# A change to a kernel

A Trainium2 kernel in raw Bass. Each change is traced through the code before it is run; then its result is given, and at the end why.

## The inputs

From the reference program:

~~~python
D_MODEL = 1024
BATCH = 1
SEQ = 256
DEPTH = 2
CTX_LEN = 256
GRID_W = 64
N_EVEN = (DEPTH + 1) // 2
N_ODD = DEPTH // 2
EPS = 1e-6
CONV_W = 3
SSD_HEADS = 8
SSD_HEAD_DIM = 64
SSD_INNER = SSD_HEADS * SSD_HEAD_DIM
SSD_GROUPS = 2
SSD_STATE = 64
SSD_CHUNK = 128
SSD_CONV_DIM = SSD_INNER + 2 * SSD_GROUPS * SSD_STATE
ATT_Q_HEADS = 8
ATT_KV_HEADS = 2
ATT_HEAD_DIM = 64
ATT_BLOCK = 128
WINDOW = 128
ROPE_THETA = 10000.0
ML_HEADS = 8
ML_QK_DIM = 64
ML_V_DIM = 128
ML_CHUNK = 128
ML_INNER = ML_HEADS * ML_V_DIM
ML_QKV = 2 * ML_HEADS * ML_QK_DIM + ML_INNER
N_EXPERTS = 16
N_GROUPS = 4
TOPK_GROUP = 1
TOP_K = 2
D_EXPERT = 512
EVEN_SIZES = (SSD_INNER, SSD_CONV_DIM, 2 * SSD_HEADS, ATT_Q_HEADS * ATT_HEAD_DIM, ATT_KV_HEADS * ATT_HEAD_DIM, ATT_KV_HEADS * ATT_HEAD_DIM)
EVEN_IN = sum(EVEN_SIZES)
EVEN_MIX = SSD_INNER + ATT_Q_HEADS * ATT_HEAD_DIM
ODD_SIZES = (ML_QKV, ML_INNER, 2 * ML_HEADS, 2 * ML_HEADS)
ODD_IN = sum(ODD_SIZES)
~~~

The reference program's inputs, by name, type and shape:

~~~text
x: float32 [1, 256, 1024]
c: float32 [1, 1024]
ctx: float32 [1, 256, 1024]
c_ctx: float32 [1024]
router_w: float32 [1024, 16]
router_b: float32 [16]
norm_mix: float32 [2, 1024]
norm_ffn: float32 [2, 1024]
w_mod: float32 [2, 1024, 6144]
b_mod: float32 [2, 6144]
ev_w_in: float32 [1, 1024, 2064]
ev_conv_w: float32 [1, 3, 768]
ev_conv_b: float32 [1, 768]
ev_dt_bias: float32 [1, 2, 8]
ev_a_log: float32 [1, 2, 8]
ev_d_skip: float32 [1, 8]
ev_ssd_norm: float32 [1, 512]
ev_q_norm: float32 [1, 64]
ev_k_norm: float32 [1, 64]
ev_sink: float32 [1, 8]
ev_w_out: float32 [1, 1024, 1024]
od_w_in: float32 [1, 1024, 3104]
od_conv_w: float32 [1, 3, 2048]
od_conv_b: float32 [1, 2048]
od_igate_b: float32 [1, 2, 8]
od_fgate_b: float32 [1, 2, 8]
od_head_norm: float32 [1, 1024]
od_w_out: float32 [1, 1024, 1024]
moe_w1: float32 [2, 16, 1024, 512]
moe_w3: float32 [2, 16, 1024, 512]
moe_w2: float32 [2, 16, 512, 1024]
~~~

## The kernel

This version passes the check below. Parts that the changes do not touch are left out, as marked.

~~~python
import concourse.bass as bass
from concourse import mybir
from concourse.alu_op_type import AluOpType as ALU
import numpy as np
F32 = mybir.dt.float32
BF16 = mybir.dt.bfloat16
U32 = mybir.dt.uint32
ACT = mybir.ActivationFunctionType
AX = mybir.AxisListType
P = 128
D = 1024
KD = D // P
NT = 4
TOK = NT * P
STREAM = 256
# ... lines 16 to 21 stand in the diff
XBC = 768
EV_DT, EV_Q, EV_K = 1280, 1296, 1808
QKV = 768
# ... lines 25 to 31 left out
RMAX = TOK // P
# ... lines 33 to 41 left out
def hybrid_program(nc, x, c, ctx, c_ctx, router_w, router_b, norm_mix, norm_ffn, w_mod, b_mod,
# ... lines 43 to 47 left out
    def S(name):
        if name not in sems:
            sems[name] = nc.alloc_semaphore(name)
        return sems[name]
# ... lines 52 to 62 left out
    cb = sb("cb", [P, const_b.shape[1]], BF16)
# ... lines 64 to 91 left out
    ident = cf[:, 0:P]
# ... lines 93 to 99 left out
    listadd = cf[:, 596:602]
    identb = cb[:, 0:P]
    onesb = cb[:, P:2 * P]
# ... lines 103 to 108 stand in the diff
    AREA = room - 64
    arena = sb("arena", [P, AREA])
    def view(at, shape, dt=F32):
        n = int(np.prod(shape))
        assert at + n <= AREA, (at + n, AREA)
        v = arena[:, at:at + n]
        names = "abcd"[:len(shape)]
        if len(shape) == 1:
            return v
        return v.rearrange(f"p ({' '.join(names)}) -> p {' '.join(names)}", **dict(zip(names, shape)))
    hT = view(0, [KD, TOK])
    htok = view(4096, [NT, D])
    raw = view(4096, [6, 2, STREAM + 2])
    xbcT = view(8192, [6, TOK])
# ... lines 123 to 127 left out
    sq = view(19968, [4, TOK])
    tq = view(22016, [4, TOK])
# ... lines 130 to 138 left out
    gtmp = view(4096 + 3200, [TOK])
# ... lines 140 to 142 left out
    qT = view(4096, [4, TOK])
    kT2 = view(6144, [2, TOK])
    kdup = view(7168, [NT, 4, 64])
    ptb = [view(16384 + 2048 * i, [4, 2, 2, P]) for i in range(2)]
    pbuf = [view(20480 + 512 * i, [TOK]) for i in range(3)]
    att = view(23296, [4, NT * H])
    slot1 = view(8192, [512]).bitcast(BF16).rearrange("p (j t s) -> p j t s", j=2, t=NT)
    tokat = view(8704, [192]).bitcast(BF16).rearrange("p (j t a e) -> p j t a e", j=2, t=NT, a=3)
    hdram = [nc.dram_tensor(f"hdram{l}", [n, D], F32, kind="Internal").ap() for l, n in enumerate((TOK, STREAM))]
    ydram = [nc.dram_tensor(f"ydram{l}", [2 * n, D], F32, kind="Internal").ap() for l, n in enumerate((TOK, STREAM))]
    table = [[nc.dram_tensor(f"table{l}{a}", [NCOL * P, 1], U32, kind="Internal").ap() for a in "xy"] for l in range(2)]
    psum = nc.alloc_psum_tensor("psum", [P, 8, 512], F32)
    def bank(b, n=512):
        return psum[:, b, 0:n]
# ... lines 157 to 197 left out
    pe_more, act_more, dve_more, pool_more, sp_more = (counter() for _ in range(5))
    pe, act, dve, pool, sp = nc.tensor, nc.scalar, nc.vector, nc.gpsimd, nc.sync
    def dve_step(ins):
        ins.then_inc(S("dve_step"), 1)
        dve.wait_ge(*dve_more("dve_step"))
# ... lines 203 to 205 left out
    def pool_step(ins):
        ins.then_inc(S("pool_step"), 1)
        pool.wait_ge(*pool_more("pool_step"))
# ... lines 209 to 249 left out
    def pe_setup():
        pe.wait_ge(S("first_params"), 16 * len(FIRST_PARAMS))
        pe.transpose(psum[:, 0, 0:16], rc[0:16, :], ident[0:16, 0:16]).then_inc(S("cols_full"), 1)
# ... lines 253 to 364 left out
    def act_evac_ht(l, which, tiles, k):
        act.wait_ge(*act_more("ht_full", 1 if k == 0 else 2))
        for dst, src, a, b in ht_halves(l, which, tiles, k):
            last = act.activation(dst, src, ACT.Identity, bias=b, scale=a)
        last.then_inc(S("ht_act"), 1)
# ... lines 370 to 378 left out
    def dve_norm_rows(l, which, tiles):
        dve.wait_ge(S("acol_ready"), ACOL_AFTER[l, which])
        for k in range(1, KD, 2):
            dve.wait_ge(*dve_more("ht_full", 2))
            for dst, src, a, b in ht_halves(l, which, tiles, k):
                last = dve.tensor_scalar(dst, src, a, b, ALU.mult, ALU.add)
            last.then_inc(S("ht_dve"), 1)
# ... lines 386 to 402 left out
    def pe_in_even():
        done, at = [], None
        for i, (kind, b, who) in enumerate(IN_EVEN):
# ... lines 406 to 410 left out
            if pos != at:
                weights_here(pos)
                at = pos
# ... lines 414 to 428 left out
    def act_in_even(*kinds):
        for i, (kind, b, who) in enumerate(IN_EVEN):
# ... lines 431 to 433 left out
            src = bank(i % 6)
# ... lines 435 to 447 left out
    def dve_conv(dst, src, wcol, bcol):
        dst = dst.rearrange("p (s n) -> p s n", s=src.shape[1])
        dve_step(dve.tensor_scalar(dst, src[:, :, 0:STREAM], wcol(0), bcol, ALU.mult, ALU.add))
        dve_step(dve.scalar_tensor_tensor(dst, src[:, :, 1:STREAM + 1], wcol(1), dst, ALU.mult, ALU.add))
        dve.scalar_tensor_tensor(dst, src[:, :, 2:STREAM + 2], wcol(2), dst, ALU.mult, ALU.add
                                 ).then_inc(S("conv_ready"), 1)
    def dve_in_even():
        for side in (0, STREAM + 1):
# ... lines 456 to 463 left out
        dve_step(dve.tensor_scalar(sq[0:H, 0, :], psum[0:H, 0, :], rowpar[0:H, 0:1], None, ALU.add))
        dve.tensor_scalar(sq[DIR1:ROWS, 0, :], psum[DIR1:ROWS, 0, :], rowpar[DIR1:ROWS, 0:1], None, ALU.add
                          ).then_inc(S("in_dve"), 1)
    qn = view(16384, [10, 64])
    def dve_qk_norm():
# ... lines 469 to 475 left out
        for t in range(NT):
            qk = qk_of(t)
            dve_step(dve.tensor_tensor(qk, qk, stat2[:, 1, 10 * t:10 * t + 10].unsqueeze(2).broadcast_to([P, 10, 64]), ALU.mult))
            dve_step(dve.tensor_tensor(qk, qk, qkw[:], ALU.mult))
            if lat(t):
# ... lines 481 to 484 left out
                dve_step(dve.tensor_tensor(qn, qn, sinb[:, t - 2, :].unsqueeze(1).broadcast_to([P, 10, 64]), ALU.mult))
                dve_step(dve.tensor_tensor(qk, qk, cosb[:, t - 2, :].unsqueeze(1).broadcast_to([P, 10, 64]), ALU.mult))
# ... lines 487 to 496 left out
    def dve_log1p_end(e, w, d, t):
# ... lines 498 to 501 left out
        dve_step(dve.scalar_tensor_tensor(d, d, 0.0, e, ALU.is_equal, ALU.mult))
# ... lines 503 to 509 left out
    def rows(a, q):
        return a[0:ROWS, q, :]
    def dve_true_order(dst, src, nq):
        dve_step(dve.tensor_copy(dst[0:DIR1, 0:nq, :], src[0:DIR1, 0:nq, :]))
        for q in range(nq):
            last = dve.tensor_copy(dst[DIR1:ROWS, q, :].rearrange("p (s n) -> p s n", s=2),
# ... lines 516 to 521 stand in the diff
        x0, e, w, d_ = (rows(sq, q) for q in range(4))
        dve.wait_ge(S("in_dve"), 1)
        dve_log1p_abs(x0, e)
# ... lines 525 to 529 left out
            dve_step(dve.tensor_tensor_scan(x0[:, P * st:P * st + P], ones[0:ROWS, :], e[:, P * st:P * st + P],
                                            0.0, ALU.mult, ALU.add))
        dve.tensor_copy(TOT, x0.rearrange("p (s n) -> p s n", s=4)[:, :, P - 1]).then_inc(S("row_dve"), 1)
# ... lines 533 to 538 stand in the diff
    def act_ssd_rows():
        x0, e, w, d_ = (rows(sq, q) for q in range(4))
        act_log1p_exp(e)
# ... lines 542 to 547 left out
    def pe_ssd_prepare():
        pe.wait_ge(*pe_more("conv_done", 6))
        for t in range(NT):
            for b in range(4):
                mm = pe.transpose(psum[:, t, P * b:P * b + P], xbcT[:, b, P * t:P * t + P], ident)
            mm.then_inc(S("pre_full"), 1)
        for t in range(NT):
            mm = pe.transpose(psum[:, 4, P * t:P * t + P], xbcT[:, 4, P * t:P * t + P], ident)
# ... lines 556 to 565 left out
        for t in range(NT):
            for q in range(4):
                mm = pe.transpose(psum[:, 1 + t // 2, 160 * (t % 2) + ROWS * q:160 * (t % 2) + ROWS * (q + 1)],
# ... lines 569 to 575 stand in the diff
        act.wait_ge(S("qk_normed"), 1)
        for t in range(NT):
            act.wait_ge(*act_more("pre_full"))
# ... lines 579 to 581 left out
    def dve_ssd_prepare():
# ... lines 583 to 596 left out
        dve_step(dve.tensor_tensor(ysum.rearrange("p t (h n) -> p t h n", h=H), xs.rearrange("p t (h n) -> p t h n", h=H),
                          brd[:, 0:8].unsqueeze(1).unsqueeze(3).broadcast_to([P, NT, H, 64]), ALU.mult))
    SSD_ITER = [(st, d) for st in range(4) for d in range(2)]
    def colq(t, q, d):
        return cq[:, t, q, DIR1 * d:DIR1 * d + H].unsqueeze(2).broadcast_to([P, H, 64])
    def heads(v):
        return v.rearrange("p (h n) -> p h n", h=H)
    SSD_MODS = [1] * 8
    SSD_MOD0 = [FIRST + sum(SSD_MODS[:i]) for i in range(8)]
    OUT_MOD = FIRST + sum(SSD_MODS)
    ATT = [(t, h) for t in range(NT) for h in range(H)]
# ... lines 608 to 614 stand in the diff
                pe.wait_ge(S("state_done"), i - 1)
# ... lines 616 to 621 stand in the diff
                    pe.wait_ge(S("state_done"), i)
                pe.matmul(bank(4), btok[:, t, :], xdd[i % 2], start=True, stop=True).then_inc(S("state_full"), 1)
            for g in range(2):
                if i:
# ... lines 626 to 634 stand in the diff
            if SSD_MODS[i] > 1:
                pe_mod_rows(SSD_MOD0[i] + 1)
# ... lines 637 to 642 stand in the diff
                    mm = pe.matmul(psum[:, 2, 64 * hh:64 * hh + 64], wts[g][:, h, :], xdt[i % 2][:, 64 * hh:64 * hh + 64],
                                   start=True, stop=True)
            mm.then_inc(S("ydiag_full"), 1)
            if SSD_MODS[i] > 1:
                pe_mod_cols(SSD_MOD0[i] + 1)
    def pool_ssd():
        pool.wait_ge(S("ssd_prepared"), 1)
        for i, (st, d) in enumerate(SSD_ITER):
            t = tile_of(st, d)
            if i >= 2:
                pool.wait_ge(*pool_more("ydiag_full"))
            pool_step(pool.tensor_tensor(heads(xdd[i % 2]), heads(xs[:, t, :]), colq(t, 3, d), ALU.mult))
# ... lines 655 to 662 left out
    def dve_ssd():
        for i, (st, d) in enumerate(SSD_ITER):
# ... lines 665 to 670 left out
            if st < 3:
                dve.wait_ge(*dve_more("state_full"))
                for g in range(2):
                    a = slice(64 * g, 64 * g + 64)
                    v = sbd[d][a, 256 * g:256 * g + 256]
                    col = DIR1 * d + 4 * g
                    dve_step(dve.tensor_tensor(v.rearrange("p (h n) -> p h n", h=4), v.rearrange("p (h n) -> p h n", h=4),
                                               eb[a, st, col:col + 4].unsqueeze(2).broadcast_to([64, 4, 64]), ALU.mult))
                    last = dve.tensor_tensor(v, v, psum[a, 4, 256 * g:256 * g + 256], ALU.add)
                    dve_step(last) if g == 0 else last.then_inc(S("state_done"), 1)
            for g in range(2):
# ... lines 682 to 684 left out
                dve.tensor_tensor(wts[g], bank(g).rearrange("p (h n) -> p h n", h=4),
                                  cq[:, t, 0, DIR1 * d + 4 * g:DIR1 * d + 4 * g + 4].unsqueeze(2).broadcast_to([P, 4, P]),
                                  ALU.subtract).then_inc(S("arg_ready"), 1)
            for g in range(2):
                dve.wait_ge(*dve_more("exp_ready"))
                dve.tensor_tensor(wts[g], wts[g], cbT[:, g, t, :].unsqueeze(1).broadcast_to([P, 4, P]), ALU.mult
# ... lines 691 to 729 left out
    def dve_att_prepare():
        dve.wait_ge(S("cat_full"), NT)
        for g in range(2):
            last = dve.tensor_copy(kdup[:, :, 2 * g:2 * g + 2, :],
                                   qkv[:, :, 512 + 64 * g:576 + 64 * g].unsqueeze(2).broadcast_to([P, NT, 2, 64]))
            dve_step(last) if g == 0 else last.then_inc(S("qk_ready"), 1)
# ... lines 736 to 846 left out
    def pe_grow(l, which, streams):
# ... lines 848 to 857 left out
        for _ in range(2):
            pe.wait_ge(*pe_more("grow_done"))
    def act_grow(streams, rows):
        for s in streams:
            for half in range(2):
                act.wait_ge(*act_more("grow_full"))
                act.activation(rows[s][:, 512 * half:512 * half + 512], bank(6 + half), ACT.Copy).then_inc(S("grow_done"), 1)
# ... lines 865 to 891 left out
    def pool_out(tiles):
        n = 0
        for half in range(2):
            for t in tiles:
                pool.wait_ge(*pool_more("out_done"))
# ... lines 897 to 899 left out
        pool.wait_ge(*pool_more("res_added", n))
    rawo = view(4096, [4, 2, STREAM + 2])
    accv = view(6160, [4, TOK])
    qTo = view(8208, [4, STREAM])
    kTo = view(9232, [4, TOK])
    ktok = view(11280, [NT, 512])
    vaug = view(13328, [NT, H, VA])
    og = view(17456, [2, D])
    sqo = view(19504, [5, TOK])
    tqo = view(22064, [5, TOK])
    tmpo = view(24624, [TOK])
    hacc = view(4096, [2, D])
    qk = view(6144, [2, H, P])
# ... lines 913 to 918 left out
    coq = rt[:, 0:NT * 3 * ROWS].rearrange("p (t q r) -> p t q r", t=NT, q=3)
    spb = rt[:, 480:600].rearrange("p (s r) -> p s r", s=3)
    dgo = rt[:, 600:720].rearrange("p (s r) -> p s r", s=3)
# ... lines 922 to 927 stand in the diff
    IN_ODD = [("q", b) for b in range(4)] + [("k", b) for b in range(4)] + [("v", b) for b in range(8)]
    def pe_in_odd():
        w = slot(OD0, 32)
# ... lines 931 to 933 left out
        def transposes(j):
# ... lines 935 to 939 left out
            src = kTo[:, b, :] if kind == "k" else accv[:, j % 4, :]
            for t in range(NT):
                mm = pe.transpose(psum[:, bk, P * t:P * t + P], src[:, P * t:P * t + P], ident)
            mm.then_inc(S("tok_full"), 1)
        at = None
        for j, (kind, b) in enumerate(IN_ODD):
# ... lines 946 to 951 left out
            if pos != at:
                weights_here(pos)
                at = pos
            w = slot(pos, 512)
            tok = slice(STREAM, TOK) if kind == "q" else slice(0, TOK)
# ... lines 957 to 976 left out
    def act_in_odd():
        act_log1p_exp(rows(sqo, 2))
# ... lines 979 to 985 left out
        for j, (kind, b) in enumerate(IN_ODD):
            if j == 1:
                act_log1p_ln(rows(sqo, 3))
# ... lines 989 to 994 left out
            if kind == "q":
                act.activation(rawo[:, j % 4, 1, 1:STREAM + 1], bank(bk, STREAM), ACT.Copy).then_inc(S("raw_ready"), 1)
# ... lines 997 to 1006 left out
    def dve_in_odd():
        dve_step(dve.memset(sqo[0:ROWS, :, :], 0.0))
        for side in (0, STREAM + 1):
            last = dve.memset(rawo[:, :, :, side:side + 1], 0.0)
            dve_step(last) if side == 0 else last.then_inc(S("raw_cleared"), 1)
# ... lines 1012 to 1018 left out
        dve_log1p_abs(rows(sqo, 1), rows(sqo, 2))
        def tok(j):
            kind, b = IN_ODD[j]
            dve.wait_ge(*dve_more("tok_full"))
            src = bank(4 + j % 2).rearrange("p (t n) -> p t n", t=NT)
            dst = ktok[:, :, P * b:P * b + P] if kind == "k" else vaug[:, :, b, 0:DV]
            dve.tensor_copy(dst, src).then_inc(S("tok_done"), 1)
        for j, (kind, b) in enumerate(IN_ODD):
# ... lines 1027 to 1038 left out
            if j == 0:
                dve_log1p_sum(rows(sqo, 2), rows(sqo, 3), rows(sqo, 4), tmpo[0:ROWS, :])
# ... lines 1041 to 1048 left out
    def dve_od_rows():
        v, f, e3, w4, d5 = (rows(sqo, q) for q in range(5))
        dve_log1p_end(e3, w4, d5, tmpo[0:ROWS, :])
        dve_step(dve.scalar_tensor_tensor(f, f, 0.0, w4, ALU.min, ALU.subtract))
# ... lines 1053 to 1056 left out
        dve_step(dve.tensor_tensor(v, v, b, ALU.subtract))
# ... lines 1058 to 1063 left out
        for st in range(3):
            a = slice(st, st + 1)
            dve_step(dve.tensor_tensor(T1[:, a], BL[:, a], MIN[:, a], ALU.add))
            dve_step(dve.tensor_tensor(MIN[:, st + 1:st + 2], T1[:, a], CML[:, a], ALU.max))
        dve_step(dve.tensor_tensor(SPA[:, 0:3], T1[:, 0:3], MIN[:, 1:4], ALU.subtract))
        dve_step(dve.tensor_tensor(DEL[:, 0:3], BL[:, 0:3], MIN[:, 1:4], ALU.subtract))
        lt = slice(STREAM, TOK)
# ... lines 1071 to 1074 left out
        dve_step(dve.tensor_tensor(b[:, lt], b[:, lt], w4[:, lt], ALU.subtract))
        dve_step(dve.tensor_tensor(d5[:, lt], d5[:, lt], w4[:, lt], ALU.subtract))
        dve_step(dve.memset(f[:, 3 * P:], 0.0))
        for q in (b, w4, d5):
            last = dve.memset(q[:, 0:STREAM], 0.0)
            dve_step(last) if q is not d5 else last.then_inc(S("row_dve"), 1)
# ... lines 1081 to 1086 stand in the diff
    def act_od_rows():
        v, f, b, w4, d5 = (rows(sqo, q) for q in range(5))
        act.wait_ge(*act_more("row_dve"))
        for st in range(3):
            a = slice(P * st, P * st + P)
# ... lines 1092 to 1095 left out
    def pe_ml_prepare():
        pe.wait_ge(*pe_more("tq_ready"))
        for t in range(NT):
            for j, q in enumerate((0, 1, 3)):
                mm = pe.transpose(psum[:, t // 2, 120 * (t % 2) + ROWS * j:120 * (t % 2) + ROWS * (j + 1)],
# ... lines 1101 to 1107 stand in the diff
        for n in range(4):
            t, odd = n // 2, n % 2
            for h in range(4):
                hh = 2 * h + odd
                a = 64 * odd
                mm = pe.matmul(psum[:, 3 + n, P * h:P * h + P], kTo[a:a + 64, hh // 2, STREAM + P * t:STREAM + P * t + P],
                               qTo[a:a + 64, hh // 2, P * t:P * t + P], start=True, stop=True)
            mm.then_inc(S("pre_full"), 1)
    def dve_ml_prepare():
# ... lines 1117 to 1123 left out
        for lo in range(2):
            a = slice(64 * lo, 64 * lo + 64)
            for d in range(2):
                dve_step(dve.tensor_copy(spb2[a, :, 4 * d:4 * d + 4], spb[a, :, DIR1 * d + lo:DIR1 * d + H:2]))
        for n in range(4):
            dve.wait_ge(*dve_more("pre_full"))
            last = dve.tensor_scalar(qk[:, n // 2].rearrange("p (h o) n -> p o h n", o=2)[:, n % 2],
                                     bank(3 + n).rearrange("p (h n) -> p h n", h=4), 0.125, None, ALU.mult)
            dve_step(last) if n < 3 else last.then_inc(S("ml_prepared"), 1)
# ... lines 1133 to 1135 left out
    def pe_ml():
        def decays(n):
            st, d = SSD_ITER[4 + n]
            t = tile_of(st, d)
            if n:
# ... lines 1141 to 1161 stand in the diff
            t = tile_of(st, d)
            if st >= 2:
                n = i - 4
# ... lines 1165 to 1181 left out
            if st < 3:
# ... lines 1183 to 1187 left out
                for b in range(4):
                    for lo in range(2):
                        mm = pe.matmul(sprod(i, b)[64 * lo:64 * lo + 64], ktil[:, P * b + 64 * lo:P * b + 64 * lo + 64],
                                       vaug[:, t, 2 * b + lo, :], start=True, stop=True)
                mm.then_inc(S("sprod_full"), 1)
                n_state += 1
    NUM_BANKS = [(0, slice(0, 5, 2)), (1, slice(6, 7, 2)), (2, slice(1, 6, 2)), (3, slice(7, 8, 2))]
    def dve_ml():
        def keys(st, d):
            t = tile_of(st, d)
            dve.scalar_tensor_tensor(heads(ktil), heads(ktok[:, t, :]), 0.125,
                                     coq[:, t, 1, DIR1 * d:DIR1 * d + H].unsqueeze(2).broadcast_to([P, H, 64]),
                                     ALU.mult, ALU.mult).then_inc(S("ktil_ready"), 1)
        def weights(n):
# ... lines 1202 to 1206 left out
            for g in range(2):
                dve.wait_ge(*dve_more("dec_full"))
                dve.tensor_tensor(wto[n % 2][g], bank(4 + g).rearrange("p (h n) -> p h n", h=4),
                                  coq[:, t, 0, DIR1 * d + 4 * g:DIR1 * d + 4 * g + 4].unsqueeze(2).broadcast_to([P, 4, P]),
# ... lines 1211 to 1213 left out
        for i, (st, d) in enumerate(SSD_ITER):
            t = tile_of(st, d)
            if st >= 2:
# ... lines 1217 to 1236 left out
                for b, hs in NUM_BANKS:
                    nh = len(range(*hs.indices(H)))
                    last = dve.tensor_tensor(dst.rearrange("p (h n) -> p h n", h=H)[:, hs],
                                             bank(b, nh * VA).rearrange("p (h n) -> p h n", h=nh)[:, :, 0:DV],
                                             den[:, 0, hs].unsqueeze(2).broadcast_to([P, nh, DV]), ALU.mult)
                    dve_step(last) if b < 3 else last.then_inc(S("num_done"), 1)
# ... lines 1243 to 1245 left out
            if st < 3:
# ... lines 1247 to 1249 left out
                for b in range(4):
                    v = state[d][:, b, :]
                    last = dve.scalar_tensor_tensor(v, v, spb2[:, st, 4 * d + b:4 * d + b + 1], sprod(i, b), ALU.mult, ALU.add)
                    dve_step(last) if b != 3 else last.then_inc(S("sstate_done"), 1)
# ... lines 1254 to 1293 left out
    NOWHERE = 1e6
# ... lines 1295 to 1334 left out
    def act_router(l, tiles):
# ... lines 1336 to 1350 left out
        act.activation(lrow[:, 5, :].rearrange("p (h n) -> p h n", h=2),
                       psum[0:3 * E, 7, 0:HALF].unsqueeze(1).broadcast_to([3 * E, 2, HALF]), ACT.Copy).then_inc(S("lrow_ready"), 1)
# ... lines 1353 to 1358 left out
    def dve_router(l, tiles):
# ... lines 1360 to 1392 left out
        gsel4, eq4 = (a.rearrange("p t g -> p (t g)").unsqueeze(2).broadcast_to([P, 4 * n, 4]) for a in (gsel, eq))
# ... lines 1394 to 1399 left out
        for j, oh in enumerate((oh1, oh2)):
            dve_step(dve.tensor_tensor(t16, bc(eiota.unsqueeze(1), n, E), oh, ALU.mult))
            dve_step(dve.tensor_reduce(e1[:, :, j:j + 1], t16, AX.X, ALU.add))
            dve_step(dve.tensor_tensor(tokat[:, j, 0:n], oh.unsqueeze(2).broadcast_to([P, n, 3, E]),
                                       tokparts[:, j, 0:n].unsqueeze(3).broadcast_to([P, n, 3, E]), ALU.mult))
        dve.wait_ge(*dve_more("pos_full"))
        pos = psum[:, 6, 0:E * n].rearrange("p (t e) -> p t e", t=n)
        for j, oh in enumerate((oh1, oh2)):
            dve_step(dve.tensor_tensor(t16, pos, oh, ALU.mult))
            dve_step(dve.tensor_reduce(p1[:, :, j:j + 1], t16, AX.X, ALU.add))
            dve.tensor_tensor(slot1[:, j, 0:n, :], bc(iotab.unsqueeze(1), n, P), bc(p1[:, :, j:j + 1], n, P), ALU.is_equal
# ... lines 1411 to 1416 left out
        dve.tensor_copy(lrow[:, 0:4, :].rearrange("p g (a i) -> p g a i", a=4),
                        psum[0:3 * E, 7, 0:P].rearrange("p (g i) -> p g i", g=4).unsqueeze(2).broadcast_to([3 * E, 4, 4, 32])
                        ).then_inc(S("lrow_ready"), 1)
        for bk, g0, g1 in ((3, 0, 4), (2, 4, 6)):
# ... lines 1421 to 1423 left out
            dve_step(dve.tensor_scalar(fix, lists, 0.0, NOWHERE, ALU.is_equal, ALU.mult))
            dve_step(dve.tensor_tensor(fix, fix, listadd[:, g0:g1].unsqueeze(2).broadcast_to([P, g1 - g0, E]), ALU.add))
# ... lines 1426 to 1448 left out
    def pool_table(l, tiles):
# ... lines 1450 to 1454 left out
                                            ).then_inc(S(f"scattered{l}"), 16)
        pool.wait_ge(S(f"scattered{l}"), 64 * n)
# ... lines 1457 to 1467 stand in the diff
    xq = [view(1024 * i, [D]) for i in range(NX)]
    xT = [view(3072 + 1024 * i, [KD, P]) for i in range(2)]
# ... lines 1470 to 1481 left out
    def long_list(eng, l, e):
        i = (E + 1) * l + e
        return eng.value_load(cnts[0:1, i:i + 1], min_val=0, max_val=TOK) > HALF
# ... lines 1485 to 1511 left out
    def pe_at(l, e, narrow=False):
# ... lines 1513 to 1516 left out
        for k in range(2 if narrow else KF):
            mm = pe.transpose(psum[:, 6, P * k:P * k + P], ah_block(ah[b], k, narrow), ident)
# ... lines 1519 to 1595 left out
        return pool.indirect_dma_start(rows, bass.IndirectOffsetOnAxis(ap=col, axis=0), src, None,
                                       bounds_check=rows.shape[0] - 1, oob_is_err=False)
# ... lines 1598 to 1623 left out
    def sp_load(pos, src, wait=None):
        dst = ring[:, pos % NSLOT, 0:src.shape[1] * src.shape[2]].rearrange("p (k n) -> p k n", k=src.shape[1])
        if wait is not None:
            sp.wait_ge(*wait)
        sp.dma_start(dst, src).then_inc(S(f"w_ready{pos % NSLOT}"), 16)
# ... lines 1629 to 1633 left out
    def used_by_moe(l):
        at = {}
        for e in range(E):
            for kind, sem in EXPERT_USES:
                at[load_of(kind, e)] = (sem, E * l + e + 1)
        return [at[i] for i in sorted(at)]
# ... lines 1640 to 1655 left out
    def sp_before(l):
        if l == 0:
            for dst, src in FIRST_PARAMS:
                sp.dma_start(dst, src).then_inc(S("first_params"), 16)
        srcs, base = (before0, 0) if l == 0 else (before1, OD0)
        for i, (src, _) in enumerate(srcs):
            sp_load(base + i, src, free_wait(base + i))
            if l == 0 and i == 2:
                for dst, src in TOKENS:
                    sp.dma_start(dst, src).then_inc(S("tokens_in"), 16)
            if l == 0 and i == NSLOT - 1:
                sp.wait_ge(S("zeroed"), 1)
                for dst, src in PARAMS:
                    sp.dma_start(dst, src).then_inc(S("params"), 16)
    def sp_moe(l):
        order = sorted((load_of(kind, e), kind, e) for kind in ("w1", "w3", "w2") for e in range(E))
        for i, kind, e in order:
            src = expert_src(l, kind, e)
            dst, landed, _ = home(l, i)
            free = arena_free(l, i) if i % MSLOT in ARENA_SLOTS else free_wait(ring_pos(l, i))
            sp.wait_ge(*free)
            sp.dma_start(dst.rearrange("p (k n) -> p k n", k=src.shape[1]), src).then_inc(landed, 16)
    def extra_rounds(eng, l, tiles, body, ahead=None):
        eng.wait_ge(S("rows_ready"), l + 1)
        longest = eng.value_load(flag[0:1, l:l + 1], min_val=0, max_val=TOK)
# ... lines 1681 to 1687 left out
    def extra(l, name):
        return S(f"extra_{name}{l}")
    XPOS = [MOE_BASE[l] + IN_RING for l in range(2)]
    def sp_extra(l, tiles):
# ... lines 1692 to 1705 stand in the diff
            for b in range(2):
                pool.wait_ge(S(f"ystored{b}"), 16 * 8 * (l + 1))
            pool_table(l, tiles)
# ... lines 1709 to 1721 stand in the diff
    def pe_extra(l, tiles):
        def body(r, e, n):
            pe.wait_ge(extra(l, "gathered"), n * 16 + 16)
            for k in range(KD):
                mm = pe.transpose(psum[:, 4 + k // 4, P * (k % 4):P * (k % 4) + P],
                                  xq[0].rearrange("p (n k) -> p k n", k=KD)[:, k, :], ident)
            mm.then_inc(extra(l, "xt"), 1)
            pe.wait_ge(extra(l, "w"), n * 48 + 48)
            pe.wait_ge(extra(l, "xtout"), n + 1)
# ... lines 1731 to 1734 left out
            mm.then_inc(extra(l, "h"), 1)
            pe.wait_ge(extra(l, "a"), n + 1)
            for k in range(KF):
                mm = pe.transpose(psum[:, 6, P * k:P * k + P], ah_block(ah[0], k, False), ident)
            mm.then_inc(extra(l, "at"), 1)
            pe.wait_ge(extra(l, "atout"), n + 1)
# ... lines 1741 to 1744 left out
            mm.then_inc(extra(l, "y"), 1)
# ... lines 1746 to 1749 left out
    def act_extra(l, tiles):
        def body(r, e, n):
            act.wait_ge(extra(l, "xt"), n + 1)
            act.activation(flat(xT[0][:, 0:4, :]), bank(4), ACT.Copy)
            act.activation(flat(xT[0][:, 4:8, :]), bank(5), ACT.Copy).then_inc(extra(l, "xtout"), 1)
            act.wait_ge(extra(l, "h"), n + 1)
            act.activation(ah[0], bank(0), ACT.Silu).then_inc(extra(l, "sil"), 1)
        extra_rounds(act, l, tiles, body)
    def dve_extra(l, tiles):
        def body(r, e, n):
            dve.wait_ge(extra(l, "sil"), n + 1)
            dve.tensor_tensor(ah[0], ah[0], bank(1), ALU.mult).then_inc(extra(l, "a"), 1)
            dve.wait_ge(extra(l, "at"), n + 1)
            dve.tensor_copy(flat(aT[0]), bank(6)).then_inc(extra(l, "atout"), 1)
            dve.wait_ge(extra(l, "y"), n + 1)
            dve.tensor_copy(yb[0][:, 0:512], bank(2))
            dve.tensor_copy(yb[0][:, 512:1024], bank(3)).then_inc(extra(l, "yout"), 1)
# ... lines 1767 to 1776 left out
    def pool_combine_add(tiles):
        for i, t in enumerate(tiles[:-1]):
            pool.wait_ge(*pool_more("y_gated"))
# ... lines 1780 to 1784 left out
    def dve_combine(l, tiles):
        dve.wait_ge(S("grow_done"), GROW_AFTER[l][1])
        for i, t in enumerate(tiles):
# ... lines 1788 to 1791 left out
            last = i == len(tiles) - 1
            g = grow_comb[0 if lat(t) else 1]
            if last:
# ... lines 1795 to 1802 left out
    with nc.Block() as block:
        @block.sync
        def _(eng):
# ... lines 1806 to 1811 left out
            for i, t in enumerate(LAT):
                sp.wait_ge(S("comb_done"), NT + i + 1)
                sp.dma_start(out[0, P * i:P * i + P, :], xres[:, t, :]).then_inc(S("stored"), 16)
            sp.wait_ge(S("stored"), 32)
        @block.gpsimd
# ... lines 1817 to 1822 stand in the diff
            pool_moe(0)
            pool_extra(0, ALL)
# ... lines 1825 to 1830 stand in the diff
            pool_extra(1, LAT)
            pool_combine(1, LAT)
            pool_combine_add(LAT)
        @block.scalar
        def _(eng):
# ... lines 1836 to 1877 left out
        def _(eng):
# ... lines 1879 to 1919 left out
        def _(eng):
# ... lines 1921 to 1952 left out
def constants():
    f = np.zeros((P, 602), np.float32)
    f[:, 0:P] = np.eye(P)
    f[:, 128:144] = np.arange(E)
    f[:, 144:160] = E - np.arange(E)
    f[:, 160:164] = np.arange(P)[:, None] + P * np.arange(NT)
    f[:, 164:292] = 1.0
    n = 16
    inv = 10000.0 ** (-np.arange(n, dtype=np.float32) / n)
    pos = np.arange(STREAM)
    ang = np.concatenate([(pos // 64)[:, None] * inv, (pos // 64)[:, None] * inv,
                          (pos % 64)[:, None] * inv, (pos % 64)[:, None] * inv], axis=1).astype(np.float32)
    cos, sin = np.cos(ang), np.sin(ang)
# ... lines 1966 to 1969 left out
    for l, (token, choice) in enumerate(((4, 0), (2, 1), (4, 2))):
        for part, scale in enumerate((token, token, choice)):
            f[E * part:E * (part + 1), 548 + E * l:548 + E * (l + 1)] = scale * np.eye(E)
# ... lines 1973 to 1979 stand in the diff
        b[:, at:at + 3 * NT:3] = P * np.arange(NT)
        b[:, at + 1:at + 3 * NT:3] = np.arange(P)[:, None] + 1
        b[:, at + 2:at + 3 * NT:3] = j
    i = np.arange(P)
    b[:, 0:P] = np.eye(P)
    b[:, P:2 * P] = 1.0
    b[:, 2 * P:3 * P] = i[:, None] < i[None, :]
    b[:, 384:896] = np.tile(np.where(i[:, None] > i[None, :], NEG, 0.0), (1, 4))
    b[:, 896:1408] = np.tile(np.where(i[:, None] < i[None, :], NEG, 0.0), (1, 4))
    for t in range(2):
        key = np.arange(STREAM)[None, :]
        far = np.abs(key - (P * t + i[:, None])) > P
        b[:, 1408 + 512 * t + 256:1408 + 512 * (t + 1)] = np.where(far, NEG, 0.0)
    return f, b.astype(mybir.dt.np(BF16))
# ... lines 1994 to 1998 left out
def kernel(**inputs):
# ... lines 2000 to 2004 left out
    for name, a in [(n, inputs[n]) for n in INPUTS] + [("const_f", const_f), ("const_b", const_b)]:
        a = np.ascontiguousarray(a)
        arrays[f"in_{name}"] = a
        args.append(nc.dram_tensor(f"in_{name}", a.shape, mybir.dt.from_np(a.dtype), kind="ExternalInput").ap())
    args.append(nc.dram_tensor("out_x", (1, STREAM, D), F32, kind="ExternalOutput").ap())
# ... lines 2010 to 2012 left out
~~~

## The check

Each version is built for the chip and then run in the instruction-level simulator with its race detector on. The run must end, and the outputs must be finite and agree with the reference within bounds. A version can fail by a data race, a semaphore race, a deadlock, NaN or inf, wrong values, a read of memory that it has not written, or a refusal by the build. The simulator fills memory that was never written with NaN and refuses most reads of bytes that still belong to an earlier tile.

## Change 1, to the kernel above

~~~diff
--- before.py
+++ after.py
@@ -16,6 +16,7 @@
 H = 8
 DIR1 = 32
 ROWS = DIR1 + H
+PARTS = 2 * DIR1 + H
 EPS = 1e-6
 NEG = -1e30
 SSD_IN = 512
@@ -103,6 +104,7 @@
     upper = cb[:, 2 * P:3 * P]
     decmask = [cb[:, 384 + 512 * d:384 + 512 * (d + 1)] for d in range(2)]
     iotab = cb[:, 2432:2432 + P]
+    headsel = cb[0:PARTS, 2560 + 6 * NT:2560 + 6 * NT + H]
     tokparts = cb[:, 2560:2560 + 6 * NT].rearrange("p (j t a) -> p j t a", j=2, t=NT)
     attmask = [cb[:, 1408 + 512 * i:1408 + 512 * (i + 1)] for i in range(2)]
     room = (nc.sbuf_bytes_remaining() if callable(nc.sbuf_bytes_remaining) else nc.sbuf_bytes_remaining) // 4
@@ -516,6 +518,27 @@
                                    src[DIR1:ROWS, q, :].rearrange("p (s n) -> p s n", s=2)[:, :, ::-1])
             dve_step(last) if q < nq - 1 else last.then_inc(S("tq_ready"), 1)
         dve.wait_ge(*dve_more("tq_ready"))
+    def dve_split(x, a, b, rest):
+        dve_step(dve.tensor_copy(a[0:ROWS], x))
+        dve_step(dve.tensor_tensor(rest[0:ROWS], x, a[0:ROWS], ALU.subtract))
+        dve_step(dve.tensor_copy(b[0:ROWS], rest[0:ROWS]))
+    def pool_split(i, a, b, rest, parts):
+        pool.wait_ge(S("dg_ready"), 2 * i + 1)
+        for d in range(2):
+            pool_step(pool.memset(parts[d][0:PARTS], 0.0))
+        for d in range(2):
+            src = slice(DIR1 * d, DIR1 * d + H)
+            pool_step(pool.tensor_copy(parts[d][0:H], a[src]))
+            pool_step(pool.tensor_copy(parts[d][DIR1:ROWS], b[src]))
+            last = pool.tensor_tensor(parts[d][2 * DIR1:PARTS], rest[src], b[src], ALU.subtract)
+            last.then_inc(S("pool_step" if d == 0 else "dg_ready"), 1)
+            if d == 0:
+                pool.wait_ge(*pool_more("pool_step"))
+        pool.wait_ge(S("dg_ready"), 2 * i + 2)
+    def halfview(at, n):
+        return view(at, [n // 2]).bitcast(BF16)
+    SSD_SPLIT = (halfview(19968, TOK), halfview(20224, TOK), view(20480, [TOK]))
+    ssd_parts = [halfview(24704 + 256 * d, TOK) for d in range(2)]
     TOT = stat[0:ROWS, 8:12]
     ETOT = stat[0:ROWS, 12:16]
     def dve_ssd_rows():
@@ -533,6 +556,7 @@
         dve.wait_ge(*dve_more("row_act"))
         dve_step(dve.tensor_tensor(d_, d_, w, ALU.mult))
         dve_true_order(tq, sq, 4)
+        dve_split(rows(tq, 0), *SSD_SPLIT)
         dve.tensor_tensor(dg[0:ROWS, :, :], ETOT.unsqueeze(2).broadcast_to([ROWS, 4, ROWS]),
                           ident[0:ROWS, 0:ROWS].unsqueeze(1).broadcast_to([ROWS, 4, ROWS]), ALU.mult
                           ).then_inc(S("dg_ready"), 1)
@@ -569,7 +593,7 @@
                                   tq[0:ROWS, q, P * t:P * t + P], ident[0:ROWS, 0:ROWS])
             if t % 2:
                 mm.then_inc(S("pre_full"), 1)
-        pe.wait_ge(*pe_more("dg_ready"))
+        pe.wait_ge(S("dg_ready"), 1)
         pe.matmul(bank(3, 4 * ROWS), ones[0:ROWS, :], dg[0:ROWS, :, :].rearrange("p s r -> p (s r)"), start=True, stop=True
                   ).then_inc(S("pre_full"), 1)
     def act_ssd_prepare():
@@ -608,7 +632,11 @@
     ATT_LEFT = 2 * MODC - OUT_MOD - 1
     ATT_MOD = {(len(ATT) // ATT_LEFT) * (j + 1) - 1: OUT_MOD + 1 + j for j in range(ATT_LEFT)}
     def pe_ssd():
+        def keep_busy(n):
+            for _ in range(n):
+                pe.matmul(bank(5), identb, decmask[0], start=True, stop=True)
         pe.wait_ge(S("ssd_prepared"), 1)
+        pe.wait_ge(S("dg_ready"), 2)
         for i, (st, d) in enumerate(SSD_ITER):
             t = tile_of(st, d)
             if st > 0:
@@ -616,6 +644,8 @@
                 if st > 1 or d > 0:
                     pe.wait_ge(S("yoff_done"), i - 2)
                 pe.matmul(bank(3), xbcT[:, 5, P * t:P * t + P], sbd[d], start=True, stop=True).then_inc(S("yoff_full"), 1)
+            if i:
+                keep_busy(4)
             pe.wait_ge(*pe_more("xdt_ready"))
             if st < 3:
                 if i:
@@ -626,9 +656,9 @@
                     pe.wait_ge(*pe_more("arg_ready"))
                 pe.matmul(bank(g), identb, decmask[d], start=True, stop=False)
                 for h in range(4):
-                    r = DIR1 * d + 4 * g + h
-                    mm = pe.matmul(psum[:, g, P * h:P * h + P], ident[0:ROWS, r:r + 1].broadcast_to([ROWS, P]),
-                                   tq[0:ROWS, 0, P * t:P * t + P], start=False, stop=h == 3)
+                    r = 4 * g + h
+                    mm = pe.matmul(psum[:, g, P * h:P * h + P], headsel[:, r:r + 1].broadcast_to([PARTS, P]),
+                                   ssd_parts[d][0:PARTS, P * t:P * t + P], start=False, stop=h == 3)
                 mm.then_inc(S("dec_full"), 1)
             pe_mod_rows(SSD_MOD0[i])
             pe_mod_cols(SSD_MOD0[i])
@@ -637,6 +667,7 @@
             if i:
                 pe.wait_ge(*pe_more("ydiag_done"))
             for g in range(2):
+                keep_busy(4)
                 pe.wait_ge(*pe_more("wts_ready"))
                 for h in range(4):
                     hh = 4 * g + h
@@ -922,6 +953,8 @@
     den = rt[:, 720:744].rearrange("p (j h) -> p j h", j=3)
     chain = rt[:, 744:784].rearrange("p (j s) -> p j s", j=10)
     spb2 = rt[:, 784:808].rearrange("p (s r) -> p s r", s=3)
+    ML_SPLIT = (halfview(20536, TOK), halfview(20792, TOK), view(21048, [TOK]))
+    ml_parts = [halfview(at, TOK).rearrange("p (q n) -> p q n", q=2) for at in (21560, 25136)]
     BL, CML, MIN, MNEW, SPA, DEL, T1, T2 = (chain[0:ROWS, j, :] for j in range(8))
     OD0 = MOE_BASE[0] + IN_RING
     EVEN_FILLS = len(IN_EVEN)
@@ -1081,6 +1114,8 @@
     def dve_od_rows_end():
         dve.wait_ge(*dve_more("row_act"))
         dve_true_order(tqo, sqo, 5)
+        a, b, rest = (v.rearrange("p (q n) -> p q n", q=2) for v in ML_SPLIT)
+        dve_split(tqo[0:ROWS, 2:5:2, STREAM:TOK], a, b, rest)
         dve.tensor_tensor(dgo[0:ROWS, :, :], SPA[:, 0:3].unsqueeze(2).broadcast_to([ROWS, 3, ROWS]),
                           ident[0:ROWS, 0:ROWS].unsqueeze(1).broadcast_to([ROWS, 3, ROWS]), ALU.mult
                           ).then_inc(S("dg_ready"), 1)
@@ -1101,7 +1136,7 @@
                                   tqo[0:ROWS, q, P * t:P * t + P], ident[0:ROWS, 0:ROWS])
             if t % 2:
                 mm.then_inc(S("pre_full"), 1)
-        pe.wait_ge(*pe_more("dg_ready"))
+        pe.wait_ge(S("dg_ready"), 3)
         pe.matmul(bank(2, 3 * ROWS), ones[0:ROWS, :], dgo[0:ROWS, :, :].rearrange("p s r -> p (s r)"), start=True, stop=True
                   ).then_inc(S("pre_full"), 1)
         pe.wait_ge(S("conv_done"), 6 + 8)
@@ -1141,21 +1176,22 @@
                 pe.wait_ge(*pe_more("qe_ready"))
             for b in range(4):
                 for lo in range(2):
-                    r = DIR1 * d + 2 * b + lo
+                    r = 2 * b + lo
                     mm = pe.matmul(psum[64 * lo:64 * lo + 64, 6, P * b:P * b + P],
-                                   ident[0:ROWS, r:r + 1].broadcast_to([ROWS, 64]),
-                                   tqo[0:ROWS, 4, P * t:P * t + P], start=True, stop=True)
+                                   headsel[:, r:r + 1].broadcast_to([PARTS, 64]),
+                                   ml_parts[d][0:PARTS, 1, P * (t - 2):P * (t - 1)], start=True, stop=True)
             mm.then_inc(S("einter_full"), 1)
             for g in range(2):
                 if n:
                     pe.wait_ge(*pe_more("arg_ready"))
                 pe.matmul(bank(4 + g), identb, decmask[d], start=True, stop=False)
                 for h in range(4):
-                    r = DIR1 * d + 4 * g + h
-                    mm = pe.matmul(psum[:, 4 + g, P * h:P * h + P], ident[0:ROWS, r:r + 1].broadcast_to([ROWS, P]),
-                                   tqo[0:ROWS, 2, P * t:P * t + P], start=False, stop=h == 3)
+                    r = 4 * g + h
+                    mm = pe.matmul(psum[:, 4 + g, P * h:P * h + P], headsel[:, r:r + 1].broadcast_to([PARTS, P]),
+                                   ml_parts[d][0:PARTS, 0, P * (t - 2):P * (t - 1)], start=False, stop=h == 3)
                 mm.then_inc(S("dec_full"), 1)
         pe.wait_ge(S("ml_prepared"), 1)
+        pe.wait_ge(S("dg_ready"), 4)
         decays(0)
         n_state = 0
         for i, (st, d) in enumerate(SSD_ITER):
@@ -1457,11 +1493,16 @@
         for t, v in zip(table[l], (idx[:], idy)):
             pool.dma_start(v, t.rearrange("(p n) a -> p (n a)", p=P)).then_inc(S(f"scattered{l}"), 16)
         pool.wait_ge(S(f"scattered{l}"), 64 * n + 32)
-        pool_step(pool.tensor_copy(idyf, idy))
-        pool_step(pool.tensor_scalar(idyt, idyf, 0.0, NOWHERE, ALU.is_equal, ALU.mult))
-        pool_step(pool.tensor_scalar(idyf, idyf, -2.0, None, ALU.add))
-        pool_step(pool.tensor_tensor(idyf, idyf, idyt, ALU.add))
-        pool_step(pool.tensor_copy(idy, idyf))
+        pool.tensor_copy(idyf, idy).then_inc(extra(l, "turn"), 1)
+        pool.wait_ge(extra(l, "turn"), 1)
+        pool.tensor_scalar(idyt, idyf, 0.0, NOWHERE, ALU.is_equal, ALU.mult).then_inc(extra(l, "turn"), 1)
+        pool.wait_ge(extra(l, "turn"), 2)
+        pool.tensor_scalar(idyf, idyf, -2.0, None, ALU.add).then_inc(extra(l, "turn"), 1)
+        pool.wait_ge(extra(l, "turn"), 3)
+        pool.tensor_tensor(idyf, idyf, idyt, ALU.add).then_inc(extra(l, "turn"), 1)
+        pool.wait_ge(extra(l, "turn"), 4)
+        pool.tensor_copy(idy, idyf).then_inc(extra(l, "turn"), 1)
+        pool.wait_ge(extra(l, "turn"), 5)
     idy = rt[:, 0:NCOL].bitcast(U32)
     idyf, idyt = rt[:, 64:64 + NCOL], rt[:, 128:128 + NCOL]
     NX = 3
@@ -1692,14 +1733,15 @@
         def ahead():
             sp.wait_ge(S("y_full"), E * (l + 1))
         def body(r, e, n):
+            turn, last = sp.to_reg(n + 6), sp.to_reg(n + 1)
             sp.wait_ge(S("rows_ready"), l + 1)
-            sp.wait_ge(extra(l, "turn"), n + 1)
+            sp.wait_ge(extra(l, "turn"), turn)
             for i, kind in enumerate(("w1", "w3", "w2")):
                 src = expert_src(l, kind, e)
                 dst = ring[:, (XPOS[l] + i) % NSLOT, :].rearrange("p (k n) -> p k n", k=src.shape[1])
                 sp.dma_start(dst, src).then_inc(extra(l, "w"), 16)
             sp.wait_ge(S("rows_ready"), l + 1)
-            sp.wait_ge(extra(l, "y"), n + 1)
+            sp.wait_ge(extra(l, "y"), last)
         extra_rounds(sp, l, tiles, body, ahead)
     def pool_extra(l, tiles):
         def ahead():
@@ -1709,13 +1751,13 @@
         def body(r, e, n):
             pool.tensor_copy(idxg[:, 0:1], idx[:, bass.ds(r * E + e, 1)])
             pool.tensor_copy(idxg[:, 1:2], idy[:, bass.ds(r * E + e, 1)]).then_inc(extra(l, "turn"), 1)
-            turn = pool.to_reg(n + 1)
+            turn, last = pool.to_reg(n + 6), pool.to_reg(n + 1)
             pool.wait_ge(S("rows_ready"), l + 1)
             pool.wait_ge(extra(l, "turn"), turn)
             pool.indirect_dma_start(xq[0], None, hdram[l], bass.IndirectOffsetOnAxis(ap=idxg[:, 0:1], axis=0)
                                     ).then_inc(extra(l, "gathered"), 16)
             pool.wait_ge(S("rows_ready"), l + 1)
-            pool.wait_ge(extra(l, "yout"), n + 1)
+            pool.wait_ge(extra(l, "yout"), last)
             scatter_y(l, ydram[l], yb[0], idxg[:, 1:2]).then_inc(extra(l, "stored"), 16)
             pool.wait_ge(extra(l, "stored"), n * 16 + 16)
         extra_rounds(pool, l, tiles, body, ahead)
@@ -1817,6 +1859,7 @@
         def _(eng):
             pool.wait_ge(S("in_full"), 4)
             pool_zero(0)
+            pool_split(0, *SSD_SPLIT, ssd_parts)
             pool_ssd()
             pool_out(ALL)
             pool_dispatch(0, ALL)
@@ -1825,6 +1868,7 @@
             pool_combine(0, ALL)
             pool_combine_add(ALL)
             pool_zero(1)
+            pool_split(1, *(v.rearrange("p (q n) -> p q n", q=2) for v in ML_SPLIT), ml_parts)
             pool_out(LAT)
             pool_dispatch(1, LAT)
             pool_moe(1)
@@ -1973,7 +2017,8 @@
     f[:, 596:600] = (np.arange(P) // 32 - 4)[:, None]
     f[:, 600] = -2
     f[:, 601] = np.arange(P) // 64 - 4
-    b = np.zeros((P, 2560 + 6 * NT), np.float32)
+    b = np.zeros((P, 2560 + 6 * NT + H), np.float32)
+    b[:, 2560 + 6 * NT:] = np.arange(P)[:, None] % DIR1 == np.arange(H)
     b[:, 2432:2560] = np.arange(P)
     for j in range(2):
         at = 2560 + 3 * NT * j
~~~

### Trace

1. Hunks in order.
- `PARTS = 2 * DIR1 + H` is 72.
- `headsel` is a bf16 view of `cb`, rows 0:72, columns 2584:2592.
- `dve_split`, `pool_split` and `halfview` are new, with `SSD_SPLIT` at arena words 19968, 20224 and 20480, and `ssd_parts` at 24704 and 24960.
- `dve_ssd_rows` gains a split before its `dg_ready` increment.
- `pe_ssd_prepare` waits `dg_ready` 1.
- `pe_ssd` waits `dg_ready` 2, gains `keep_busy` on bank 5, and its decay matmuls take bf16 operands.
- `ML_SPLIT` is at 20536, 20792 and 21048; `ml_parts` at 21560 and 25136.
- The odd layer gets the same split, waits of 3 and 4, and new operands for banks 4, 5 and 6.
- `pool_table` counts on `extra(l, "turn")` 1 to 5; the waits in `sp_extra` and `pool_extra` become `n + 6`.
- The Pool stream calls `pool_split` twice.
- `const_b` is 8 columns wider.

2. Is `headsel` filled properly? The array has 2560+24+8 = 2592 columns. `b[:, 2560 + 6 * NT:]` fills 2584:2592 with `p % 32 == h`. The later loop writes from 2560 and 2572, each for 12 columns, so it ends at 2583. The `tokparts` view ends at 2584. Column r is one on partitions r, 32+r and 64+r below 72, and zero elsewhere. `cb` takes its width from `const_b.shape[1]`, so the DMA covers the columns. Growth is 16 bytes per partition.

3. Does the arithmetic keep the values? `a = bf16(x)`, `rest = x - a`, `b = bf16(rest)`, and Pool writes `rest - b` as bf16. Three bf16 terms carry about the 24 bits of fp32. The matmul adds them in fp32 PSUM through the three ones of `headsel`. For d=1, h=5, the old row was 37; the new source slice 32:40 gives row 37 in `parts[1]` rows 5, 37 and 69, and `r = 5` selects all three. The same value comes out in every output row.

4. Are all 72 contraction rows written? `pool_step(pool.memset(parts[d][0:PARTS], 0.0))` covers rows 0:72, and then 0:8, 32:40 and 64:72 are replaced. Gap rows 8:32 and 40:64 are zero, so no NaN times zero arises. `a[0:ROWS]`, `b[0:ROWS]` and `rest[0:ROWS]` are written before Pool reads 0:8 or 32:40. `tq[0:ROWS]` was already contracted whole, so its rows 8:32 hold finite values.

5. Operand rules. The Pool operands are all SBUF. Start partitions are 0, 32 and 64 with 8 rows, or 0 with 72. The two inputs of the Pool subtract start on the same partition. DVE's subtract has both inputs at partition 0, so the different-quadrant hazard of the Trainium skill's VectorE page is absent. Both matmul operands are bf16; K is 72 and M is 128 or 64. The mask matmul opens the group with `start=True` and the four head matmuls have `start=False`, as before.

6. Order inside the split. Every DVE instruction in `dve_split` is a `dve_step`, so it has completed before the next. `dve_true_order` ends with `dve.wait_ge(*dve_more("tq_ready"))`, so all reads of `sq` by those copies are over before 19968 to 20992 (`sq` quantities 0 and 1) is overwritten. ACT's row work was awaited through `row_act`. PE reads `tq`, at 22016 and up. DVE raises `dg_ready` after the split; Pool reads after waiting 1. On Pool both memsets and all copies are stepped; the d=0 subtract increments `pool_step` and is awaited, and the d=1 subtract increments `dg_ready` and is awaited at 2. This satisfies the GPSIMD warning that consecutive Pool instructions are no barrier between cores.

7. Can different increments meet the `dg_ready` waits? Values: DVE 1, Pool 2, DVE 3, Pool 4. Pool's second increment follows its wait for 1. PE cannot enter the SSD loop before 2, and DVE's `dve_ssd` needs PE's results, so DVE's third increment comes after Pool's first one. Pool waits 3 before its second. PE waits 1, 2, 3, 4 in that order. Each value has one producer. Both printed `pe_more("dg_ready")` calls are replaced, so no stale counter remains.

8. Deadlock? Pool formerly went from `pool_zero(0)` to a wait for `ssd_prepared`; the new wait for `dg_ready` 1 is met by DVE before that, in `dve_ssd_rows`. For layer 1, Pool waits 3 after `pool_zero(1)`. DVE reaches it from projections and row work, and the next Pool work is `pool_out(LAT)`, which comes later still. PE's wait for 4 then depends on Pool having passed `pool_combine_add` and `pool_zero(1)`. The body of `pool_zero` is left out; nothing printed makes it wait for PE's odd recurrence.

9. Odd layout. `sqo` is 19504 to 22064. `ML_SPLIT` spans 20536 to 21560, and `ml_parts[0]` 21560 to 21816, all inside `sqo` after its copy to `tqo`. `tqo` is 22064 to 24624 and `tmpo` ends at 25136, where `ml_parts[1]` begins, ending at 25392. None of the five regions overlaps another. The source `tqo[0:ROWS, 2:5:2, STREAM:TOK]` is [40, 2, 256]: index 0 is q=2, index 1 is q=4. Halfviews of 512 bf16 rearranged with q=2 have the same shape. Decays run only for `st >= 2`, latent tiles 2 and 3, giving columns 0:128 and 128:256. The decay matmuls use index 0 and the inter ones index 1, as the old q=2 and q=4.

10. Other tenants of those words. `ssd_parts` covers 24704 to 25216; printed even views end at 24064 (`tq`), and `att` is at 23296 to 23424. `tmpo` overlaps it but belongs to layer 1. `ptb[1]` and `pbuf` overlap `SSD_SPLIT`, but they are attention buffers, and PE's SSD loop cannot start before Pool finished the split. Lines 130-138, 913-918 and the arena slots of the MoE are left out, so neither their overlap nor AREA against 25392 can be checked.

11. `keep_busy` writes bank 5 with `identb` and `decmask[0]`, finite constants. In the SSD loop printed banks are 0, 1 decay, 2 ydiag, 3 yoff, 4 state. Does another engine read bank 5 then? The collision rule of the Trainium skill's PSUM page would make it a fault. PE enters after `ssd_prepared`, which follows DVE's preparation reads. The banks of `pe_mod_rows` and `pe_mod_cols` are left out; that is the open spot. Later PE writers of bank 5 follow in queue order, and their readers wait on their own semaphores. Each dummy has `start=True, stop=True`, so it clears only bank 5's bits.

12. The `turn` hunk. `pool_table` waits `64 * n` on an absolute count, so it fits one call per layer, the one in `ahead`. It raises `turn` to 5, each increment awaited. Round n=0 increments to 6; SP and Pool wait `n + 6` = 6. Round n=3 raises it to 9 and the wait is 9. The `y` and `yout` waits still use `n + 1`, through `last`. SP's wait cannot be met by the five table increments alone. The removed `pool_step` calls take their own counter entries with them, so later `pool_more("pool_step")` values stay in line.

13. Weighing. Values, initialisation, semaphores and operand rules close on printed lines. The riskiest new access is PE's read of `ssd_parts`, closed by `pe.wait_ge(S("dg_ready"), 2)` after Pool's counted subtract. What stays open is placement: bank 5 against the modulation work, and 24704 to 25392 against unseen arena tenants. If either fails, it could appear as a data race or as wrong values. The forecast is a pass.

Verdict before the run: it passes the check (chance of passing: 77 in 100).

### Result

The version passed the check. It also gave the right result on a Trainium2 chip.

## Why change 1 passed

A near version deadlocked:

~~~text
DeadlockException: Deadlock detected!
simulate(): machine quiescent with 67 timeline(s) still parked — deadlock:
  core 0 I-1239: parked on SemWait { wait: SyncWait { sync_type: semaphore, id: 131, ant_name: Some("pool_step"), wait_mode: sem_ge_imm, wait_value: Some(21), wait_reg: None }, receive_overhead_ns: 35 }
  core 0 I-2742: parked on SemWait { wait: SyncWait { sync_type: semaphore, id: 179, ant_name: Some("arg_ready"), wait_mode: sem_ge_imm, wait_value: Some(17), wait_reg: None }, receive_overhead_ns: 8 }
[cut]
~~~

From that version to this one (the hunks that bear on the fault; 5 others are left out):

~~~diff
--- before.py
+++ after.py
@@ -1488,9 +1494,14 @@
             pool.dma_start(v, t.rearrange("(p n) a -> p (n a)", p=P)).then_inc(S(f"scattered{l}"), 16)
         pool.wait_ge(S(f"scattered{l}"), 64 * n + 32)
-        pool_step(pool.tensor_copy(idyf, idy))
-        pool_step(pool.tensor_scalar(idyt, idyf, 0.0, NOWHERE, ALU.is_equal, ALU.mult))
-        pool_step(pool.tensor_scalar(idyf, idyf, -2.0, None, ALU.add))
-        pool_step(pool.tensor_tensor(idyf, idyf, idyt, ALU.add))
-        pool_step(pool.tensor_copy(idy, idyf))
+        pool.tensor_copy(idyf, idy).then_inc(extra(l, "turn"), 1)
+        pool.wait_ge(extra(l, "turn"), 1)
+        pool.tensor_scalar(idyt, idyf, 0.0, NOWHERE, ALU.is_equal, ALU.mult).then_inc(extra(l, "turn"), 1)
+        pool.wait_ge(extra(l, "turn"), 2)
+        pool.tensor_scalar(idyf, idyf, -2.0, None, ALU.add).then_inc(extra(l, "turn"), 1)
+        pool.wait_ge(extra(l, "turn"), 3)
+        pool.tensor_tensor(idyf, idyf, idyt, ALU.add).then_inc(extra(l, "turn"), 1)
+        pool.wait_ge(extra(l, "turn"), 4)
+        pool.tensor_copy(idy, idyf).then_inc(extra(l, "turn"), 1)
+        pool.wait_ge(extra(l, "turn"), 5)
     idy = rt[:, 0:NCOL].bitcast(U32)
     idyf, idyt = rt[:, 64:64 + NCOL], rt[:, 128:128 + NCOL]
@@ -1723,6 +1734,7 @@
             sp.wait_ge(S("y_full"), E * (l + 1))
         def body(r, e, n):
+            turn, last = sp.to_reg(n + 6), sp.to_reg(n + 1)
             sp.wait_ge(S("rows_ready"), l + 1)
-            sp.wait_ge(extra(l, "turn"), n + 1)
+            sp.wait_ge(extra(l, "turn"), turn)
             for i, kind in enumerate(("w1", "w3", "w2")):
                 src = expert_src(l, kind, e)
@@ -1740,5 +1752,5 @@
             pool.tensor_copy(idxg[:, 0:1], idx[:, bass.ds(r * E + e, 1)])
             pool.tensor_copy(idxg[:, 1:2], idy[:, bass.ds(r * E + e, 1)]).then_inc(extra(l, "turn"), 1)
-            turn = pool.to_reg(n + 1)
+            turn, last = pool.to_reg(n + 6), pool.to_reg(n + 1)
             pool.wait_ge(S("rows_ready"), l + 1)
             pool.wait_ge(extra(l, "turn"), turn)
~~~

The easiest place to break it was Pool's step counter. `pool_step` pairs an increment at run time with a threshold counted while the program is built. `pool_table` is called only from `ahead` in `pool_extra`, behind `longest = eng.value_load(flag[0:1, l:l + 1], ...)`. The branch itself is left out, but the message fits a body that was skipped.

Recount for the near version: `pool_split(0, ...)` takes 7 steps, and the printed step in `pool_ssd` takes 8, giving 15. The five steps in `pool_table` bring the built count to 20, so the first memset of `pool_split(1, ...)` waits for 21. With the five skipped, the semaphore reaches only 16. The message reads `pool_step`, value 21.

Pool then never raises `dg_ready` to 4, and PE stops before `decays(0)`. The `arg_ready` wait for 17 is the first one past layer 0's 16 increments, likely ACT's.

This version counts the five on `extra(l, "turn")`, with absolute waits 1 to 5 and rounds at `n + 6`. Every printed user of that semaphore sits inside the same extra rounds, so a skip leaves no later wait short.

The kernel before the change had the same five steps. With the rounds of both layers skipped it was safe, because no printed `pool_step` followed outside `pool_table`; `pool_split(1, ...)` adds the first. Layer 1's own `pool_table` would still have fallen short had only layer 0's rounds been skipped.

The trace in hindsight. Step 12 decided the case, but only partly. It saw that the removed calls "take their own counter entries with them" and that later values stay in line. It did not say that those calls sit in work that can be skipped at run time, which is the reason the move was needed, and it traced only the taken path. Step 7 closes the `dg_ready` order, and steps 2 to 6 and 9 recount correctly.

Steps 8, 10 and 11 left doubts on unseen lines: `pool_zero`, other arena tenants, and the banks of `pe_mod_rows` and `pe_mod_cols`. The clean run with the race detector settles these for the paths that ran. The right result on the chip agrees. The extra rounds, if skipped, were not run.

To carry over. When a change adds a user of a semaphore whose thresholds are counted at build time, check whether any earlier increment of it sits in work that can be skipped at run time, and recount the first later wait with that work skipped.
